# A change to a kernel

A Trainium2 kernel in raw Bass. Each change is traced through the code before it is run; then its result is given, and at the end why.

## The inputs

From the reference program:

~~~python
D_MODEL = 2048
BATCH = 1
SEQ = 256
DEPTH = 1
GDN_HEAD_DIM = 128
GDN_HEADS = D_MODEL // GDN_HEAD_DIM
GDN_WIDTH = GDN_HEADS * GDN_HEAD_DIM
CONV_K = 4
CHUNK = 64
SWA_HEAD_DIM = 64
SWA_Q_HEADS = D_MODEL // SWA_HEAD_DIM
SWA_KV_HEADS = SWA_Q_HEADS // 8
SWA_Q_WIDTH = SWA_Q_HEADS * SWA_HEAD_DIM
SWA_KV_WIDTH = SWA_KV_HEADS * SWA_HEAD_DIM
WINDOW = 128
N_BRANCH = 2
D_FF = 4 * D_MODEL
PROJ_SIZES = (3 * GDN_WIDTH, GDN_WIDTH, GDN_HEADS, GDN_HEADS, SWA_Q_WIDTH, SWA_KV_WIDTH, SWA_KV_WIDTH, N_BRANCH * D_MODEL)
D_IN = 3 * GDN_WIDTH + GDN_WIDTH + 2 * GDN_HEADS + SWA_Q_WIDTH + 2 * SWA_KV_WIDTH + N_BRANCH * D_MODEL
NORM_EPS = 1e-6
kernel_name = "hybrid_gdn_swa_gated_parallel_trunk"
_drawn_inputs = setup_inputs
def setup_inputs(seed: int = 0) -> dict:
    key = jax.random.key(seed)
    ks = jax.random.split(key, 16)
    f32 = jnp.float32
    nrm = lambda k, shape, scale: jax.random.normal(k, shape, f32) * scale
    dt = jnp.exp(jax.random.uniform(ks[5], (DEPTH, GDN_HEADS), f32, np.log(1e-3), np.log(1e-1)))
    return {
        "x": jax.random.normal(ks[0], (BATCH, SEQ, D_MODEL), f32),
        "norm1_g": 1.0 + nrm(ks[1], (DEPTH, D_MODEL), 0.02),
        "w_in": nrm(ks[2], (DEPTH, D_MODEL, D_IN), D_MODEL ** -0.5),
        "conv_w": nrm(ks[3], (DEPTH, CONV_K, 3 * GDN_WIDTH), CONV_K ** -0.5),
        "a_log": jnp.log(jax.random.uniform(ks[4], (DEPTH, GDN_HEADS), f32, 1.0, 16.0)),
        "dt_bias": dt + jnp.log(-jnp.expm1(-dt)),
        "gdn_norm_g": 1.0 + nrm(ks[6], (DEPTH, GDN_HEAD_DIM), 0.02),
        "attn_sinks": nrm(ks[7], (DEPTH, SWA_Q_HEADS), 0.5),
        "w_branch_gdn": nrm(ks[8], (DEPTH, GDN_WIDTH, D_MODEL), GDN_WIDTH ** -0.5),
        "w_branch_swa": nrm(ks[9], (DEPTH, SWA_Q_WIDTH, D_MODEL), SWA_Q_WIDTH ** -0.5),
        "w_out": nrm(ks[10], (DEPTH, D_MODEL, D_MODEL), D_MODEL ** -0.5),
        "norm2_g": 1.0 + nrm(ks[11], (DEPTH, D_MODEL), 0.02),
        "w_ff_up": nrm(ks[12], (DEPTH, D_MODEL, D_FF), D_MODEL ** -0.5),
        "w_ff_down": nrm(ks[13], (DEPTH, D_FF, D_MODEL), D_FF ** -0.5),
        "final_norm_g": 1.0 + nrm(ks[14], (D_MODEL,), 0.02),
    }
def setup_inputs(seed=0):
    import zlib
    import numpy as np
    out = dict(_drawn_inputs(seed))
    spreads = {}
    factors = {'norm1_g': 4.347,
     'gdn_norm_g': 8.0,
     'attn_sinks': 142.203,
     'norm2_g': 12.745,
     'final_norm_g': 21.416}
    for name, (base, spread) in spreads.items():
        noise = np.random.default_rng([zlib.crc32(name.encode()), seed]).standard_normal(out[name].shape)
        drawn = base * np.exp(spread * noise) if base else spread * noise
        out[name] = jnp.asarray(drawn.astype(out[name].dtype))
    for name, factor in factors.items():
        out[name] = (out[name] * factor).astype(out[name].dtype)
    return out
~~~

## The kernel

This version passes the check below. Parts that the changes do not touch are left out, as marked.

~~~python
from contextlib import ExitStack
import concourse.bass as bass
from concourse import mybir
import numpy as np
ALU = mybir.AluOpType
ACT = mybir.ActivationFunctionType
F32 = mybir.dt.float32
F32R = mybir.dt.float32r
AX_X = mybir.AxisListType.X
P = 128
T = 256
NT = T // P
# ... lines 13 to 15 left out
NB = 512
HG = 4
NG = 4
C = 64
NCH = T // C
U = NT * HG
HQ = 8
# ... lines 23 to 36 left out
CH_HALF = FF_UP * CPO + FF_DOWN * 2 * CPO
N_CHUNKS = CH_FF + 2 * CH_HALF
G, BETA, BHALF, K_OUT, Q_OUT, K_DEC, DCOL, CHDEC0, CHDEC1 = range(9)
M_AT, M_X, M_U, M_V, M_B0, M_B1, M_KQ = range(7)
ITEM_K, ITEM_Q, ITEM_V, ITEM_Z = range(4)
FRONT = {ITEM_K: 0, ITEM_Q: 1, ITEM_V: 25, ITEM_Z: 37}
BANK = {ITEM_K: 0, ITEM_Q: 2, ITEM_V: 2, ITEM_Z: 2}
TAPS = {ITEM_K: (0, 1, 2), ITEM_Q: (3, 5, 7), ITEM_V: (26, 28, 31)}
TANH = {ITEM_K: 3, ITEM_Q: 9, ITEM_V: 32}
SILU = {ITEM_K: 4, ITEM_Q: 10, ITEM_V: 33}
BACK = {ITEM_K: 10, ITEM_Q: 16, ITEM_V: 34}
# ... lines 48 to 56 stand in the diff
            return where.enter_context(nc.sbuf_tensor(name, shape, dt))
        def sem(name):
            return ctx.enter_context(nc.semaphore(name))
        masks = sb("masks_sb", [P, 5 * P + 12 * C])
        colp = sb("colp_sb", [P, 48 * 4 + 2 * KT + 3])
        rowp = sb("rowp_sb", [P, 128])
        stat = sb("stat", [P, 32])
        part = sb("part", [P, NT, 4])
        align = sb("align", [P, 208])
        raw = sb("raw", [P, RING, CK * NB])
        w_hi = sb("w_hi", [P, RING, CK * NB], F32R)
        w_lo = sb("w_lo", [P, RING, CK * NB], F32R)
        hT_hi = sb("hT_hi", [P, KT, T], F32R)
        hT_lo = sb("hT_lo", [P, KT, T], F32R)
        xres = sb("xres", [P, NT, D])
        kT = sb("kT", [P, 4, T])
        vs = sb("vs", [P, NT, 4 * C])
# ... lines 74 to 76 left out
        with ExitStack() as mixers:
            og_hi = sb("og_hi", [P, KT, T], F32R, mixers)
            og_lo = sb("og_lo", [P, KT, T], F32R, mixers)
            with ExitStack() as gdn:
                rawg = sb("rawg", [P, 4, NT, NB], where=gdn)
                cT = sb("cT", [P, HG, T], where=gdn)
# ... lines 83 to 86 left out
                zs = sb("zs", [P, HG, T], where=gdn)
                mats = sb("mats", [P, 7, U, C], where=gdn)
                solve = sb("solve", [P, U, 2, C], where=gdn)
                S = sb("S", [P, HG, P], where=gdn)
# ... lines 91 to 94 left out
            with ExitStack() as swa:
                os_hi = sb("os_hi", [P, KT, T], F32R, swa)
                os_lo = sb("os_lo", [P, KT, T], F32R, swa)
                gb = sb("gb", [P, NT, NB], where=swa)
                qfix = sb("qfix", [P, NT, NB], where=swa)
                qTs = sb("qTs", [P, 4, T], where=swa)
                kfix = sb("kfix", [P, T], where=swa)
                vfix = sb("vfix", [P, NT, C], where=swa)
                dist = sb("dist_sb", [P, 3 * P], where=swa)
                sbuf_s = sb("sbuf_s", [P, 2, 3 * P], where=swa)
                prob = sb("prob", [P, 2, 3 * P], where=swa)
                probT = sb("probT", [P, 2, 3 * P], where=swa)
                oS = sb("oS", [P, NT, NB], where=swa)
                slf = sb("slf", [P, 2, HQ], where=swa)
                r3 = sb("r3", [P, HQ, 3], where=swa)
                negm = sb("negm", [P, HQ, 2], where=swa)
                lsum = sb("lsum", [P, HQ, 2], where=swa)
                esink = sb("esink", [P, HQ, 2], where=swa)
        with ExitStack() as mlp:
            act_hi = sb("act_hi", [P, 32, T], F32R, mlp)
            act_lo = sb("act_lo", [P, 32, T], F32R, mlp)
# ... lines 116 to 119 left out
        J = ctx.enter_context(nc.psum_tensor("J", [P, 4, NB], F32))
        ident, tri, tri_swap, chunk_ones, ones = (masks[:, i * P:(i + 1) * P] for i in range(5))
        (tri64, eye64, low, upi, up, nlow1, nup1, *up_level) = (
            masks[:, 5 * P + i * C:5 * P + (i + 1) * C] for i in range(12))
# ... lines 124 to 175 left out
        dist_in, qfix_done, fix_done, q_T, qT_a, qT_d = (
            sem(n) for n in ("dist_in", "qfix_done", "fix_done", "q_T", "qT_a", "qT_d"))
        score_done, bias_done, max_link, negm_done, exps_done = (
            sem(n) for n in ("score_done", "bias_done", "max_link", "negm_done", "exps_done"))
        p_T, pT_copied, pv_done, l_link, oS_done = (sem(n) for n in ("p_T", "pT_copied", "pv_done", "l_link", "oS_done"))
# ... lines 181 to 187 left out
        def _(sp):
# ... lines 189 to 203 left out
            sp.dma_start(dist[:], dist_d).then_inc(dist_in, 16)
            stream(first_swa, OUT_FF * CPO // RING)
            sp.dma_start(fgain[:], fgain_d).then_inc(dist_in, 16)
# ... lines 207 to 212 left out
        def _(pe):
            mm, tr = nc.tensor.matmul, nc.tensor.transpose
# ... lines 215 to 254 left out
            def gdn_step(h, g):
# ... lines 256 to 265 left out
                for n in (ITEM_K, ITEM_Q, ITEM_V):
                    if h == BACK[n]:
# ... lines 268 to 271 left out
                        for t in range(NT):
                            for m in range(HG):
                                ins = tr(J[:, BANK[n] + t, m * P:(m + 1) * P], src[:, m, t * P:(t + 1) * P], ident)
                        ins.then_inc(back_T, 1)
                if h == TK or h == TQ:
# ... lines 277 to 279 left out
                    for t in range(NT):
                        for m in range(HG):
                            ins = tr(J[:, 2 * n + t, m * P:(m + 1) * P], src[:, t, m * P:(m + 1) * P], ident)
                    ins.then_inc(qk_T, 1)
                if h == ROWS:
                    pe.wait_ge(rows_rhs, 2 * g + 2)
                    pe.wait_ge(conv_tap, 9 * g + 6)
                    mm(J[:, 2], chunk_ones, mat(M_B0), start=True, stop=True)
                    mm(J[:, 3], chunk_ones, mat(M_B1), start=True, stop=True).then_inc(rows_done, 1)
                if h == KKQ:
# ... lines 290 to 292 left out
                    for bank in range(2):
                        for u in range(U):
                            t, hd = divmod(u, HG)
                            for ck in range(2):
                                c = 2 * t + ck
                                kc = kq[:, hd, c * P + ck * C:c * P + ck * C + C]
                                qc = kq[:, hd, c * P + (1 - ck) * C:c * P + (1 - ck) * C + C]
                                ins = mm(J[ck * C:ck * C + C, 2 + bank, u * C:(u + 1) * C], kc,
                                         qc if bank else kc, start=True, stop=True)
                    ins.then_inc(kkq_done, 1)
                def per_chunk(bank, lhs, rhs, done):
                    for u in range(U):
                        for ck in range(2):
                            r = slice(ck * C, ck * C + C)
                            ins = mm(J[r, bank, u * C:(u + 1) * C], lhs[r, u], rhs[r, u], start=True, stop=True)
# ... lines 308 to 330 left out
                for c in range(NCH):
                    t, ck = divmod(c, 2)
                    kr = slice(ck * C, ck * C + C)
                    if h == P1[c]:
# ... lines 335 to 337 left out
                        for hd in range(HG):
                            ins = mm(J[:, 0, hd * P:(hd + 1) * P], kq[:, hd, c * P:(c + 1) * P], S[:, hd],
                                     start=True, stop=True)
                        ins.then_inc(p1_done, 1)
                    if h == P2[c]:
# ... lines 343 to 345 left out
                        for hd in range(HG):
                            ins = mm(J[:, 1, hd * P:(hd + 1) * P], solve[kr, t * HG + hd].rearrange("p a c -> p (a c)"),
                                     RH[kr, hd * P:(hd + 1) * P], start=True, stop=True)
                        ins.then_inc(p2_done, 1)
                    if h == P3[c]:
                        pe.wait_ge(vo_done, NCH * g + (c + 1))
                        if c == 0:
                            pe.wait_ge(kdec_done, g + 1)
                        for hd in range(HG):
                            ins = mm(J[:, 2, hd * P:(hd + 1) * P], kn[kr, t, hd * P:(hd + 1) * P],
                                     VO[kr, hd * P:(hd + 1) * P], start=True, stop=True)
                        ins.then_inc(p3_done, 1)
                if h == OT:
                    pe.wait_ge(on_done, g + 1)
                    turn_group(qn, 0, o_T)
            def swa_step(h, j):
                if h == 3:
# ... lines 363 to 398 stand in the diff
                    pe.wait_ge(params_in, 48)
                    pe.wait_ge(wba_ready, 2)
                    for t in range(NT):
                        tok = slice(t * P, (t + 1) * P)
                        for kt in range(KT):
                            w = slice(kt * 32, (kt + 1) * 32)
                            o = J[:, 0, t * 32:(t + 1) * 32]
                            mm(o, hT_hi[:, kt, tok], wba_hi[:, w], start=(kt == 0), stop=False)
                            mm(o, hT_hi[:, kt, tok], wba_lo[:, w], start=False, stop=False)
                            ins = mm(o, hT_lo[:, kt, tok], wba_hi[:, w], start=False, stop=(kt == KT - 1))
                    ins.then_inc(ba_done, 1)
                if h == 32:
                    pe.wait_ge(g_ready, 3)
                    gall = sc[:, G].rearrange("p t h -> p (t h)")
                    for i, lhs in enumerate((tri, chunk_ones, tri_swap)):
                        mm(J[:, 1, i * 32:(i + 1) * 32], lhs, gall, start=True, stop=True)
                    mm(J[:, 1, 96:160], ones, sc[:, CHDEC0:CHDEC1 + 1].rearrange("p c t h -> p (c t h)"),
# ... lines 416 to 442 left out
            def kv_step(h):
                gdn_step(h, NG - 1)
                if h == 66:
                    pe.wait_ge(kv_a, 1)
                    pe.wait_ge(kv_d, 1)
                    for m in range(4):
                        for t in range(NT):
                            ins = tr(J[:, 2 + m // 2, (m % 2) * T + t * P:(m % 2) * T + (t + 1) * P],
                                     kdup[:, t, m * P:(m + 1) * P], ident)
# ... lines 452 to 510 left out
        def _(act):
            A = nc.scalar.activation
            def split(q, k):
# ... lines 514 to 519 left out
                A(w_hi[:, slot], raw[:, slot], ACT.Copy).then_inc(hi_ready, 1)
# ... lines 521 to 540 left out
            def squares(i, dst):
                w = slice(i * NB, (i + 1) * NB)
                for t in range(NT):
                    ins = A(dst[:, t, w], xres[:, t, w], ACT.Square, accum_out=part[:, t, i:i + 1])
# ... lines 545 to 559 left out
            def gdn_step(h, g):
# ... lines 561 to 566 left out
                for n in (ITEM_K, ITEM_Q, ITEM_V):
                    if h == FRONT[n]:
# ... lines 569 to 575 left out
                        for m in range(HG):
                            ins = A(dst[:, m], J[:, BANK[n] + m // 2, (m % 2) * T:(m % 2 + 1) * T], ACT.Copy,
# ... lines 578 to 583 left out
                for n, dst, dst3 in ((ITEM_K, kn, kn3), (ITEM_Q, qn, qn3)):
                    if h == BACK[n]:
                        act.wait_ge(back_T, 3 * g + (n + 1))
                        for u in range(U):
                            ins = A(dst3[:, u], J[:, BANK[n] + u // HG, (u % HG) * P:(u % HG + 1) * P], ACT.Square,
                                    accum_out=rg[:, 0 if n == ITEM_K else 1, u:u + 1])
                        ins.then_inc(nsq_done, 1)
                    if h == NORM[n]:
                        act.wait_ge(nr_done, 2 * g + (n + 1))
                        for u in range(U):
                            ins = A(dst3[:, u], J[:, BANK[n] + u // HG, (u % HG) * P:(u % HG + 1) * P], ACT.Copy,
                                    scale=rg[:, n, u:u + 1])
                        ins.then_inc(norm_done, 1)
                if h == TK:
                    act.wait_ge(qk_T, 2 * g + 1)
                    dst = kq[:, :, 0:T].rearrange("p h (a c) -> p h a c", a=4)[:, :, 0:4:3]
                    A(dst, J[:, 0].rearrange("p (h a c) -> p h a c", h=HG, a=2), ACT.Copy).then_inc(kq_a, 1)
                if h == TQ:
                    act.wait_ge(qk_T, 2 * g + 2)
                    for t in range(NT):
                        ins = A(kq[:, :, t * T + C:t * T + C + P], J[:, 2 + t].rearrange("p (h t) -> p h t", h=HG), ACT.Copy)
                    ins.then_inc(kq_a, 1)
                if h == ROWS:
                    act.wait_ge(arg_done, g + 1)
                    A(mat(M_X), mat(M_X), ACT.Exp)
                    A(mat(M_U), mat(M_U), ACT.Exp, scale=-1.0)
                    A(mat(M_B0), J[:, 3].rearrange("p (u c) -> p u c", u=U), ACT.Copy).then_inc(exp_done, 1)
                for lv in range(LEVELS):
                    if h == INV + 3 * lv:
                        act.wait_ge(vpass, LEVELS * g + (lv + 1))
                        A(mat(M_V), J[:, 0].rearrange("p (u c) -> p u c", u=U), ACT.Copy).then_inc(vcopy, 1)
                if h == QTM:
                    act.wait_ge(qt_done, g + 1)
                    for ck in range(2):
                        r = slice(ck * C, ck * C + C)
                        ins = A(solve[r, :, 1 - ck], J[r, 3].rearrange("p (u c) -> p u c", u=U), ACT.Copy)
                    ins.then_inc(qt_copied, 1)
                for c in range(NCH):
                    if h == P2[c]:
                        act.wait_ge(p2_done, NCH * g + (c + 1))
                        A(VO, J[:, 1], ACT.Copy).then_inc(vo_done, 1)
                for t in range(NT):
                    if h == P2[2 * t + 1] + 1:
                        act.wait_ge(o_done, NCH * g + (2 * t + 2))
                        for u in range(t * HG, (t + 1) * HG):
                            ins = A(cT2[:, u * P:(u + 1) * P], qn3[:, u], ACT.Square, accum_out=rg[:, 2, u:u + 1])
                        ins.then_inc(osq_done, 1)
                if h == OT:
                    for b in range(2):
                        act.wait_ge(og_f, 2 * g + (3 + b))
                        A(og_hi[:, bass.ds(g * HG + 2 * b, 2), :], cT[:, 2 * b:2 * b + 2], ACT.Copy).then_inc(og_hi_done, 1)
            def swa_step(h, j):
                if h == 0:
                    act.wait_ge(sq_d, 4)
                    act.wait_ge(sq_a, 4)
                    A(qfix[:], xres[:, :, bass.ds(j * NB, NB)], ACT.Copy).then_inc(qfix_done, 1)
# ... lines 640 to 658 stand in the diff
                        ins = A(os_hi[:, bass.ds(j * 4 + 2 * b, 2), :], J[:, b].rearrange("p (a t) -> p a t", a=2), ACT.Copy)
                    ins.then_inc(os_hi_done, 1)
            act.dma_start(masks[:, 0:P], masks_d[:, 0:P]).then_inc(ident_in, 16)
            act.dma_start(colp[:], colp_d).then_inc(colp_in, 16)
            act.wait_ge(colp_in, 16)
            for k in range(AHEAD):
                split(0, k)
                if k < 2:
                    turn(0, k)
            tb, e, l, ea = ba[:, 64:96], ba[:, 128:160], ba[:, 160:192], ba[:, 192:224]
            ba3 = ba[:, 0:64].rearrange("p (t b h) -> p t b h", t=NT, b=2)
            def decay_step(h):
                if h < 2 * 2 * 4 and h % 2 == 0:
                    i, t = divmod(h // 2, NT)
                    w = slice(i * NB, (i + 1) * NB)
                    act.wait_ge(x_in[i], 16)
                    A(nat1[:, t, w], xres[:, t, w], ACT.Square, accum_out=part[:, t, i:i + 1]).then_inc(ssq_x, 1)
                if h == 17:
                    act.wait_ge(params_in, 48)
                    A(wba_hi[:], w_ba_sb, ACT.Copy).then_inc(wba_ready, 1)
                if h == 20:
                    act.wait_ge(ba_link, 1)
                    A(tb.rearrange("p (t h) -> p t h", t=NT), ba3[:, :, 0], ACT.Tanh, scale=0.5)
                    A(ea, a_log, ACT.Exp).then_inc(ba_act, 1)
# ... lines 683 to 685 left out
                    A(e, e, ACT.Exp, scale=-1.0).then_inc(ba_act, 1)
                    act.wait_ge(ba_act, 3)
                    A(l, e, ACT.Ln, bias=1.0).then_inc(ba_act, 1)
                if h == 32:
                    act.wait_ge(decay_done, 1)
                    fl = lambda k: sc[:, k].rearrange("p t h -> p (t h)")
                    A(fl(K_OUT), J[:, 1, 0:32], ACT.Exp)
                    A(fl(DCOL), J[:, 1, 0:32], ACT.Copy)
                    A(fl(Q_OUT), J[:, 1, 64:96], ACT.Exp)
                    A(sc[:, CHDEC0:CHDEC1 + 1].rearrange("p c t h -> p (c t h)"), J[:, 1, 96:160], ACT.Exp).then_inc(ba_act, 1)
                    act.wait_ge(ba_link, 6)
                    A(fl(K_DEC), fl(K_DEC), ACT.Exp).then_inc(ba_act, 1)
# ... lines 698 to 702 left out
            def window(q0, jobs):
                for n in range(4):
                    def ops(n=n):
                        if isinstance(q0, int) and n == 0:
                            act.wait_ge(r_x, 3)
                        A(rawg[:, n, 0], acc[:, n % 2, 0], ACT.Copy, scale=row_scale(0, 0)).then_inc(rawg_a, 1)
# ... lines 709 to 713 left out
            def kv_step(h):
                gdn_step(h, NG - 1)
                if h == 66:
                    act.wait_ge(kv_T, 1)
                    for b in range(2):
                        ins = A(kT[:, 2 * b:2 * b + 2], J[:, 2 + b].rearrange("p (a t) -> p a t", a=2), ACT.Copy)
                    ins.then_inc(kT_done, 1)
            for n in range(5):
                def ops(n=n):
                    if n == 0:
                        act.wait_ge(front_T, 4 * NG - 3)
                        A(kdup[:, 0].rearrange("p (k d c) -> p k d c", k=4, d=2),
                          acc[:, 0, 0, 0:T].rearrange("p (k c) -> p k c", k=4).unsqueeze(2).broadcast_to([P, 4, 2, C]), ACT.Copy,
                          scale=row_scale(0, 0))
                        A(vs[:, 0], acc[:, 0, 0, T:2 * T], ACT.Copy, scale=row_scale(0, 0)).then_inc(kv_a, 1)
                    else:
                        A(xres[:, 0, (n - 1) * NB:n * NB], acc[:, n % 2, 0], ACT.Copy,
# ... lines 731 to 799 left out
        def _(dve):
            V = nc.vector
            tt, ts, stt = V.tensor_tensor, V.tensor_scalar, V.scalar_tensor_tensor
            def split(q, k):
# ... lines 804 to 807 left out
                tt(w_lo[:, slot], raw[:, slot], w_hi[:, slot].bitcast(F32), ALU.subtract).then_inc(lo_ready, 1)
# ... lines 809 to 826 left out
            def gdn_step(h, g):
                if h == 0:
# ... lines 829 to 832 left out
                    V.tensor_copy(cwg[:], conv_w[:, :, bass.ds(g * HG, HG), :]).then_inc(par_ready, 1)
# ... lines 834 to 839 left out
                for i, n, dst in ((0, ITEM_K, kn3), (1, ITEM_Q, qn3)):
                    if h == BACK[n] + 1:
                        dve.wait_ge(nsq_done, 2 * g + (i + 1))
                        f = (1.0, float(P))[i]
                        ts(rg[:, i], rg[:, i], f, 4 * EPS * f, ALU.mult, ALU.add).then_inc(nssq_done, 1)
                for n in (ITEM_K, ITEM_Q, ITEM_V):
# ... lines 846 to 857 left out
                    if h == SILU[n]:
                        dve.wait_ge(tanh_done, 4 * g + (n + 1))
                        dst, th = (qnT, vbT) if n == ITEM_Q else (cT[:], zs[:])
                        stt(out=dst, in0=th, scalar=1.0, in1=dst, op0=ALU.add, op1=ALU.mult).then_inc(silu_done, 1)
                if h == BACK[ITEM_V] + 1:
                    dve.wait_ge(back_T, 3 * g + 3)
                    for t in range(NT):
                        ins = tt(vb3[:, t * HG:(t + 1) * HG], J[:, 2 + t].rearrange("p (h e) -> p h e", h=HG),
                                 wide(scu(BHALF)[:, t * HG:(t + 1) * HG], P), ALU.mult)
                    ins.then_inc(vb_done, 1)
                if h == ROWS:
                    dve.wait_ge(rows_done, g + 1)
                    tt(mat(M_V), J[:, 2].rearrange("p (u c) -> p u c", u=U), wide(scu(DCOL), C), ALU.subtract).then_inc(x0_link, 1)
                    dve.wait_ge(x0_link, g + 1)
                    ts(mat(M_X), mat(M_V), 0.0, None, ALU.min)
                    ts(mat(M_U), mat(M_V), 0.0, None, ALU.max).then_inc(arg_done, 1)
                if h == TK:
                    dve.wait_ge(qk_T, 2 * g + 1)
                    dst = kq[:, :, T:2 * T].rearrange("p h (a c) -> p h a c", a=4)[:, :, 0:4:3]
                    V.tensor_copy(dst, J[:, 1].rearrange("p (h a c) -> p h a c", h=HG, a=2)).then_inc(kq_d, 1)
                if h == KKQ:
# ... lines 879 to 881 left out
                    tt(mat(M_V), kk, mat(M_V), ALU.mult)
                    tt(mat(M_AT), kk, mat(M_B1), ALU.mult)
                    tt(mat(M_KQ), kqp, mat(M_KQ), ALU.mult).then_inc(at_ready, 1)
                if h == KKQ + 1:
                    dve.wait_ge(at_ready, g + 1)
                    tt(mat(M_U), mat(M_AT), over(nup1, U), ALU.mult).then_inc(u0_ready, 1)
                    dve.wait_ge(u0_ready, 2 * g + 1)
                    tt(mat(M_U), mat(M_U), over(eye64, U), ALU.add).then_inc(u0_ready, 1)
                for lv in range(LEVELS):
                    if h == INV + 3 * lv + 1:
                        dve.wait_ge(zpass, LEVELS * g + (lv + 1))
                        tt(mat(M_X), mat(M_X), J[:, 1].rearrange("p (u c) -> p u c", u=U), ALU.subtract)
                        z = J[:, 0].rearrange("p (u c) -> p u c", u=U)
                        if lv < LEVELS - 1:
                            tt(mat(M_U), mat(M_U), z, ALU.subtract).then_inc(inv_done, 1)
                            continue
                        for ck in range(2):
                            r = slice(ck * C, ck * C + C)
                            ins = tt(solve[r, :, ck], mats[r, M_U], z[r], ALU.subtract)
                        ins.then_inc(inv_done, 1)
                        V.memset(S[:], 0.0).then_inc(s_ready, 1)
                for c in range(NCH):
                    t, ck = divmod(c, 2)
                    kr, qr = slice(ck * C, ck * C + C), slice((1 - ck) * C, (2 - ck) * C)
                    if h == P1[c]:
# ... lines 907 to 909 left out
                        for hd in range(HG):
                            ins = stt(out=RH[kr, hd * P:(hd + 1) * P], in0=J[kr, 0, hd * P:(hd + 1) * P],
                                      scalar=scg[kr, K_OUT, t, hd:hd + 1], in1=vb[kr, t, hd * P:(hd + 1) * P],
                                      op0=ALU.mult, op1=ALU.add)
                        ins.then_inc(rh_done, 1)
                    if h == P2[c]:
                        dve.wait_ge(vo_done, NCH * g + (c + 1))
                        for hd in range(HG):
                            ins = stt(out=qn[qr, t, hd * P:(hd + 1) * P], in0=J[qr, 0, hd * P:(hd + 1) * P],
                                      scalar=scg[qr, Q_OUT, t, hd:hd + 1], in1=VO[qr, hd * P:(hd + 1) * P],
                                      op0=ALU.mult, op1=ALU.add)
                        ins.then_inc(o_done, 1)
                    if h == P3[c]:
                        dve.wait_ge(p3_done, 3 * g + (c + 1))
                        dve.wait_ge(s_ready, NCH * g + (c + 1))
                        for hd in range(HG):
                            ins = stt(out=S[:, hd], in0=S[:, hd], scalar=scg[:, CHDEC0 + ck, t, hd:hd + 1],
                                      in1=J[:, 2, hd * P:(hd + 1) * P], op0=ALU.mult, op1=ALU.add)
                        ins.then_inc(s_ready, 1)
                if h == P2[-1] + 2:
                    dve.wait_ge(osq_done, 2 * g + 2)
                    ts(rg[:, 2], rg[:, 2], 4.0 / P, 4 * EPS, ALU.mult, ALU.add).then_inc(ossq_done, 1)
                if h == P2[-1] + 4:
                    dve.wait_ge(or_done, g + 1)
                    tt(qn3, qn3, wide(rg[:, 2], P), ALU.mult).then_inc(on_done, 1)
                if h == OT:
                    dve.wait_ge(o_T, g + 1)
                    for b in range(2):
# ... lines 938 to 940 left out
                        for a in range(2):
                            ins = stt(out=oo[:, :, a], in0=src[:, :, 1 - a], scalar=gdn_gain, in1=zz[:, :, a],
                                      op0=ALU.mult, op1=ALU.mult)
                        ins.then_inc(og_f, 1)
                    for b in range(2):
                        dve.wait_ge(og_hi_done, 2 * g + (b + 1))
                        heads = bass.ds(g * HG + 2 * b, 2)
                        tt(og_lo[:, heads, :], cT[:, 2 * b:2 * b + 2], og_hi[:, heads, :].bitcast(F32),
                           ALU.subtract).then_inc(og_lo_done, 1)
            def swa_step(h, j):
                if h == 0:
                    dve.wait_ge(kT_done, 1)
                    dve.wait_ge(kv_d, 1)
                    V.tensor_copy(kfix[:], kT[:, bass.ds(j, 1), :].rearrange("p a t -> p (a t)"))
                    V.tensor_copy(vfix[:], vs[:, :, bass.ds(j * C, C)])
                    V.tensor_copy(slf[:], rowp[:, 64:128].rearrange("p (a n) -> p a n", a=2)[:, :, bass.ds(j * HQ, HQ)]).then_inc(fix_done, 1)
# ... lines 957 to 989 stand in the diff
                        ins = tt(os_lo[:, bass.ds(j * 4 + 2 * b, 2), :], J[:, b].rearrange("p (a t) -> p a t", a=2),
                                 os_hi[:, bass.ds(j * 4 + 2 * b, 2), :].bitcast(F32), ALU.subtract)
                    ins.then_inc(os_lo_done, 1)
            def row_sums(k):
                dve.wait_ge(ssq_x, 4 * k + 8)
                V.tensor_reduce(stat[:, 0:2], part[:], AX_X, ALU.add).then_inc(sum_link, 1)
                dve.wait_ge(sum_link, k + 1)
                ts(stat[:, 0:2], stat[:, 0:2], 1.0 / D, EPS, ALU.mult, ALU.add).then_inc(sum_ready, 1)
            def turn_last(k, then=None):
                def job(h):
                    if h == 4 or h == 6:
# ... lines 1001 to 1016 left out
            def decay_step(h):
                if h == 15:
                    row_sums(0)
                if h == 17:
                    dve.wait_ge(wba_ready, 1)
                    tt(wba_lo[:], w_ba_sb, wba_hi[:].bitcast(F32), ALU.subtract).then_inc(wba_ready, 1)
                if h == 20:
                    dve.wait_ge(ba_done, 1)
                    for t in range(NT):
                        ins = ts(ba[:, t * 32:(t + 1) * 32], J[:, 0, t * 32:(t + 1) * 32], row_scale(0, t), None, ALU.mult)
                    ins.then_inc(ba_link, 1)
                    dve.wait_ge(ba_link, 1)
                    tt(a2.rearrange("p (t h) -> p t h", t=NT), ba3[:, :, 1], dt_bias.rearrange("p (t h) -> p t h", t=NT),
                       ALU.add).then_inc(ba_link, 1)
                    dve.wait_ge(ba_link, 2)
                    ts(mx, a2, 0.0, None, ALU.max).then_inc(ba_link, 1)
                    dve.wait_ge(ba_act, 4)
                    dve.wait_ge(ba_link, 3)
                    tt(mx, mx, l, ALU.add).then_inc(ba_link, 1)
                    dve.wait_ge(ba_link, 4)
                    stt(out=flat(G), in0=mx, scalar=-1.0, in1=ea, op0=ALU.mult, op1=ALU.mult).then_inc(g_ready, 1)
                    ts(flat(BETA), tb, 0.5, 0.5, ALU.mult, ALU.add)
                    ts(flat(BHALF), tb, 0.25, 0.25, ALU.mult, ALU.add).then_inc(ba_link, 1)
                    dve.wait_ge(g_ready, 1)
                    for ck in range(2):
                        ts(flat(CHDEC0 + ck), flat(G), chunk_sel[:, ck:ck + 1], None, ALU.mult).then_inc(g_ready, 1)
                if h == 32:
                    dve.wait_ge(ba_act, 5)
                    dve.wait_ge(ba_link, 5)
                    tt(flat(K_DEC), J[:, 1, 32:64], flat(DCOL), ALU.subtract).then_inc(ba_link, 1)
                    V.memset(S[:], 0.0).then_inc(og_f, 2)
                    stt(out=flat(K_OUT), in0=flat(K_OUT), scalar=-1.0, in1=flat(BETA), op0=ALU.mult, op1=ALU.mult
# ... lines 1049 to 1054 left out
            def window(q0, jobs):
                for n in range(4):
                    def ops(n=n):
                        if isinstance(q0, int) and n == 0:
                            dve.wait_ge(r_x, 3)
                        ts(rawg[:, n, 1], acc[:, n % 2, 1], row_scale(0, 1), None, ALU.mult).then_inc(rawg_d, 1)
# ... lines 1061 to 1065 left out
            for n in range(5):
                def ops(n=n):
                    if n == 0:
                        dve.wait_ge(front_T, 4 * NG - 3)
                        ts(kdup[:, 1].rearrange("p (k d c) -> p k d c", k=4, d=2),
                           acc[:, 0, 1, 0:T].rearrange("p (k c) -> p k c", k=4).unsqueeze(2).broadcast_to([P, 4, 2, C]),
                           row_scale(0, 1), None, ALU.mult)
                        ts(vs[:, 1], acc[:, 0, 1, T:2 * T], row_scale(0, 1), None, ALU.mult).then_inc(kv_d, 1)
                    else:
                        ts(xres[:, 1, (n - 1) * NB:n * NB], acc[:, n % 2, 1], row_scale(Q_SCALE, 1), None,
# ... lines 1076 to 1089 left out
            for j in range(4):
                q = j * 4 + OUT_MIX2 * 2
                def merge(j=j):
# ... lines 1093 to 1098 left out
                    tt(dst, dst, gb[:], ALU.add).then_inc(merged, 1)
# ... lines 1100 to 1149 left out
            dve.wait_ge(dist_in, 32)
# ... lines 1151 to 1157 left out
        def _(pool):
            tt, ts = nc.gpsimd.tensor_tensor, nc.gpsimd.tensor_scalar
            nc.gpsimd.memset(stat[:, 4:16], -0.5).then_inc(half_ready, 1)
            def row_factor(k):
                pool.wait_ge(sum_ready, k + 1)
                tt(stat[:, 16 + 2 * k:18 + 2 * k], stat[:, 0:2], stat[:, 4:6], ALU.pow).then_inc(r_x, 1)
# ... lines 1164 to 1166 left out
            for k, f in ((Q_SCALE, 0.125), (GATE_SCALE, 0.5)):
                ts(stat[:, 16 + 2 * k:18 + 2 * k], stat[:, 16:18], f, None, ALU.mult).then_inc(r_x, 1)
            def group(g):
                def power(i, wait, value, done):
                    pool.wait_ge(wait, value)
                    tt(rg[:, i], rg[:, i], stat[:, 8:16], ALU.pow).then_inc(done, 1)
                pool.wait_ge(par_ready, g + 1)
                tt(mat(M_B0), wide(scu(G), C), over(tri64, U), ALU.mult).then_inc(rows_rhs, 1)
                tt(mat(M_B1), wide(scu(BETA), C), over(eye64, U), ALU.mult).then_inc(rows_rhs, 1)
                power(0, nssq_done, 2 * g + 1, nr_done)
                pool.wait_ge(exp_done, g + 1)
                tt(mat(M_KQ), mat(M_X), over(upi, U), ALU.mult).then_inc(mask_done, 1)
                tt(mat(M_B1), mat(M_X), mat(M_B0), ALU.mult).then_inc(mask_done, 1)
                pool.wait_ge(mask_done, 5 * g + 2)
                tt(mat(M_B1), mat(M_B1), over(up, U), ALU.mult).then_inc(mask_done, 1)
                tt(mat(M_V), mat(M_U), over(low, U), ALU.mult).then_inc(mask_done, 1)
                power(1, nssq_done, 2 * g + 2, nr_done)
                pool.wait_ge(mask_done, 5 * g + 4)
                tt(mat(M_V), mat(M_V), wide(scu(BETA), C), ALU.mult).then_inc(mask_done, 1)
                pool.wait_ge(at_ready, g + 1)
                tt(mat(M_X), mat(M_V), over(nlow1, U), ALU.mult).then_inc(xu_link, 1)
                tt(mat(M_B0), mat(M_AT), over(up_level[0], U), ALU.mult).then_inc(bt_ready, 1)
                pool.wait_ge(xu_link, g + 1)
                tt(mat(M_X), mat(M_X), over(eye64, U), ALU.add).then_inc(x0_ready, 1)
                for lv in range(1, LEVELS):
                    if lv >= 2:
                        pool.wait_ge(vpass, LEVELS * g + (lv - 1))
                    tt(mat(M_B0 + lv % 2), mat(M_AT), over(up_level[lv], U), ALU.mult).then_inc(bt_ready, 1)
                    if lv == 1:
                        pool.wait_ge(qk_T, 2 * g + 1)
                        tt(kn3, kn3, wide(scu(K_DEC), P), ALU.mult).then_inc(kdec_done, 1)
# ... lines 1198 to 1282 left out
~~~

## The check

Each version is built for the chip and then run in the instruction-level simulator with its race detector on. The run must end, and the outputs must be finite and agree with the reference within bounds. A version can fail by a data race, a semaphore race, a deadlock, NaN or inf, wrong values, a read of memory that it has not written, or a refusal by the build. The simulator fills memory that was never written with NaN and refuses most reads of bytes that still belong to an earlier tile.

## Change 1, to the kernel above

~~~diff
--- before.py
+++ after.py
@@ -48,9 +48,8 @@
 NORM = {ITEM_K: 13, ITEM_Q: 19}
 ROWS, TK, TQ, KKQ, INV, QTM, OT = 11, 16, 21, 22, 25, 40, 63
 P1, P2, P3 = (40, 45, 50, 55), (42, 47, 52, 57), (44, 49, 54, None)
-SCORE = tuple(4 + 8 * s // 3 for s in range(8))
-PTURN = tuple(h + 5 for h in SCORE)
-PV = tuple(SCORE[s | 1] + 8 - (s + 1) % 2 for s in range(8))
+PAIRS = HQ // 2
+SCORE, EXPS, PTURN, PV = (4, 10, 16, 22), (6, 12, 18, 24), (10, 16, 22, 27), (16, 22, 27, 30)
 def hybrid_trunk(nc, x, weights, w_ba, colp_d, rowp_d, masks_d, dist_d, fgain_d, out):
     with ExitStack() as ctx:
         def sb(name, shape, dt=F32, where=ctx):
@@ -363,36 +362,41 @@
                     pe.wait_ge(qfix_done, j + 1)
                     pe.wait_ge(fix_done, j + 1)
                     turn_group(qfix, 0, q_T)
-                for s in range(HQ):
-                    r = slice((s % 2) * C, (s % 2) * C + C)
-                    pb = s % 2
-                    if h == SCORE[s]:
-                        if s == 0:
+                for i in range(PAIRS):
+                    if h == PV[i]:
+                        pe.wait_ge(pT_copied, PAIRS * j + (i + 1))
+                        if i:
+                            pe.wait_ge(oS_done, PAIRS * j + i)
+                        for pb in range(2):
+                            o = J[:, 2 + pb, 3 * P:4 * P]
+                            mm(o[:, 0:C], probT[:, pb, 0:P], vfix[:, 0], start=True, stop=True)
+                            mm(o[:, C:P], probT[:, pb, P:2 * P], vfix[:, 0], start=True, stop=False)
+                            ins = mm(o[:, C:P], probT[:, pb, 2 * P:3 * P], vfix[:, 1], start=False, stop=True)
+                        ins.then_inc(pv_done, 1)
+                for i in range(PAIRS):
+                    if h == PTURN[i]:
+                        pe.wait_ge(exps_done, PAIRS * j + (i + 1))
+                        if i:
+                            pe.wait_ge(pT_copied, PAIRS * j + i)
+                        for pb in range(2):
+                            for b in range(3):
+                                ins = tr(J[:, 2 + pb, b * P:(b + 1) * P], prob[:, pb, b * P:(b + 1) * P], ident)
+                        ins.then_inc(p_T, 1)
+                for i in range(PAIRS):
+                    if h == SCORE[i]:
+                        if i == 0:
                             pe.wait_ge(qT_a, j + 1)
                             pe.wait_ge(qT_d, j + 1)
                             pe.wait_ge(fix_done, j + 1)
-                        if s >= 2:
-                            pe.wait_ge(bias_done, HQ * j + (s - 1))
-                        mm(J[:, pb, 0:P], qTs[r, s // 2, 0:P], kfix[r, 0:P], start=True, stop=True)
-                        mm(J[:, pb, P:3 * P], qTs[r, s // 2, P:T], kfix[r, 0:T], start=True,
-                           stop=True).then_inc(score_done, 1)
-                    if h == PTURN[s]:
-                        pe.wait_ge(exps_done, HQ * j + (s + 1))
-                        if s:
-                            pe.wait_ge(pT_copied, HQ * j + s)
-                        for i in range(3):
-                            ins = tr(J[:, 2, i * P:(i + 1) * P], prob[:, pb, i * P:(i + 1) * P], ident)
-                        ins.then_inc(p_T, 1)
-                    if h == PV[s]:
-                        pe.wait_ge(pT_copied, HQ * j + (s + 1))
-                        if s and s % 2 == 0:
-                            pe.wait_ge(oS_done, HQ // 2 * j + s // 2)
-                        o = J[:, 3, (s % 4) * P:(s % 4 + 1) * P]
-                        mm(o[:, 0:C], probT[:, pb, 0:P], vfix[:, 0], start=True, stop=True)
-                        mm(o[:, C:P], probT[:, pb, P:2 * P], vfix[:, 0], start=True, stop=False)
-                        mm(o[:, C:P], probT[:, pb, 2 * P:3 * P], vfix[:, 1], start=False, stop=True).then_inc(pv_done, 1)
+                        else:
+                            pe.wait_ge(bias_done, PAIRS * j + i)
+                        for pb in range(2):
+                            r = slice(pb * C, pb * C + C)
+                            mm(J[:, pb, 0:P], qTs[r, i, 0:P], kfix[r, 0:P], start=True, stop=True)
+                            ins = mm(J[:, pb, P:3 * P], qTs[r, i, P:T], kfix[r, 0:T], start=True, stop=True)
+                        ins.then_inc(score_done, 1)
                 if h == 31:
-                    pe.wait_ge(oS_done, HQ // 2 * (j + 1))
+                    pe.wait_ge(oS_done, PAIRS * (j + 1))
                     turn_group(oS, 0, oS_T)
             def decay_step(h):
                 if h == 19:
@@ -640,19 +644,22 @@
                 if h == 3:
                     act.wait_ge(q_T, j + 1)
                     A(qTs[:, 0:2], J[:, 0].rearrange("p (a t) -> p a t", a=2), ACT.Copy).then_inc(qT_a, 1)
-                for s in range(HQ):
-                    pb = s % 2
-                    if h == SCORE[s]:
-                        act.wait_ge(negm_done, HQ * j + (s + 1))
-                        if s >= 2:
-                            act.wait_ge(p_T, HQ * j + (s - 1))
-                        A(prob[:, pb, 0:P], sbuf_s[:, pb, 0:P], ACT.Exp, bias=negm[:, s, 0:1], accum_out=lsum[:, s, 0:1])
-                        A(prob[:, pb, P:3 * P], sbuf_s[:, pb, P:3 * P], ACT.Exp, bias=negm[:, s, 1:2],
-                          accum_out=lsum[:, s, 1:2])
-                        A(esink[:, s], negm[:, s], ACT.Exp, bias=slf[:, 1, s:s + 1]).then_inc(exps_done, 1)
-                    if h == PTURN[s]:
-                        act.wait_ge(p_T, HQ * j + (s + 1))
-                        A(probT[:, pb], J[:, 2, 0:3 * P], ACT.Copy).then_inc(pT_copied, 1)
+                for i in range(PAIRS):
+                    if h == EXPS[i]:
+                        act.wait_ge(negm_done, PAIRS * j + (i + 1))
+                        if i:
+                            act.wait_ge(p_T, PAIRS * j + i)
+                        for pb in range(2):
+                            s = 2 * i + pb
+                            A(prob[:, pb, 0:P], sbuf_s[:, pb, 0:P], ACT.Exp, bias=negm[:, s, 0:1], accum_out=lsum[:, s, 0:1])
+                            A(prob[:, pb, P:3 * P], sbuf_s[:, pb, P:3 * P], ACT.Exp, bias=negm[:, s, 1:2],
+                              accum_out=lsum[:, s, 1:2])
+                            ins = A(esink[:, s], negm[:, s], ACT.Exp, bias=slf[:, 1, s:s + 1])
+                        ins.then_inc(exps_done, 1)
+                for i in range(PAIRS):
+                    if h == PTURN[i]:
+                        act.wait_ge(p_T, PAIRS * j + (i + 1))
+                        A(probT[:], J[:, 2:4, 0:3 * P], ACT.Copy).then_inc(pT_copied, 1)
                 if h == 31:
                     act.wait_ge(oS_T, j + 1)
                     for b in range(2):
@@ -957,33 +964,38 @@
                 if h == 3:
                     dve.wait_ge(q_T, j + 1)
                     V.tensor_copy(qTs[:, 2:4], J[:, 1].rearrange("p (a t) -> p a t", a=2)).then_inc(qT_d, 1)
-                for s in range(HQ):
-                    pb = s % 2
-                    if h == SCORE[s]:
-                        dve.wait_ge(score_done, HQ * j + (s + 1))
-                        if s == 0:
-                            dve.wait_ge(fix_done, j + 1)
-                            dve.wait_ge(dist_in, 16)
-                        if s >= 2:
-                            dve.wait_ge(exps_done, HQ * j + (s - 1))
-                        stt(out=sbuf_s[:, pb], in0=dist[:], scalar=slf[:, 0, s:s + 1], in1=J[:, pb, 0:3 * P],
-                            op0=ALU.mult, op1=ALU.add).then_inc(bias_done, 1)
-                        dve.wait_ge(bias_done, HQ * j + (s + 1))
-                        V.tensor_reduce(r3[:, s], sbuf_s[:, pb].rearrange("p (a k) -> p a k", a=3), AX_X, ALU.max).then_inc(max_link, 1)
-                        dve.wait_ge(max_link, j * (2 * HQ) + (2 * s + 1))
-                        tt(r3[:, s, 1:2], r3[:, s, 1:2], r3[:, s, 2:3], ALU.max).then_inc(max_link, 1)
-                        dve.wait_ge(max_link, j * (2 * HQ) + (2 * s + 2))
-                        ts(negm[:, s], r3[:, s, 0:2], slf[:, 1, s:s + 1], -1.0, ALU.max, ALU.mult).then_inc(negm_done, 1)
-                    if h == PV[s] and s % 2:
-                        i, pair = s // 2, slice(s - 1, s + 1)
-                        dve.wait_ge(pv_done, HQ * j + (s + 1))
+                for i in range(PAIRS):
+                    pair = slice(2 * i, 2 * i + 2)
+                    if h == PV[i]:
+                        dve.wait_ge(pv_done, PAIRS * j + (i + 1))
                         tt(lsum[:, pair], lsum[:, pair], esink[:, pair], ALU.add).then_inc(l_link, 1)
                         dve.wait_ge(l_link, j * HQ + (2 * i + 1))
                         V.reciprocal(lsum[:, pair], lsum[:, pair]).then_inc(l_link, 1)
                         dve.wait_ge(l_link, j * HQ + (2 * i + 2))
-                        tt(oS[:, :, (s - 1) * C:(s + 1) * C].rearrange("p t (s c) -> p s t c", s=2),
-                           J[:, 3, (s - 1) % 4 * P:((s - 1) % 4 + 2) * P].rearrange("p (s t c) -> p s t c", s=2, t=NT),
+                        tt(oS[:, :, 2 * i * C:(2 * i + 2) * C].rearrange("p t (s c) -> p s t c", s=2),
+                           J[:, 2:4, 3 * P:4 * P].rearrange("p s (t c) -> p s t c", t=NT),
                            lsum[:, pair].unsqueeze(3).broadcast_to([P, 2, NT, C]), ALU.mult).then_inc(oS_done, 1)
+                for i in range(PAIRS):
+                    pair = slice(2 * i, 2 * i + 2)
+                    if h == SCORE[i]:
+                        dve.wait_ge(score_done, PAIRS * j + (i + 1))
+                        if i == 0:
+                            dve.wait_ge(fix_done, j + 1)
+                            dve.wait_ge(dist_in, 16)
+                        else:
+                            dve.wait_ge(exps_done, PAIRS * j + i)
+                        for pb in range(2):
+                            ins = stt(out=sbuf_s[:, pb], in0=dist[:], scalar=slf[:, 0, 2 * i + pb:2 * i + pb + 1],
+                                      in1=J[:, pb, 0:3 * P], op0=ALU.mult, op1=ALU.add)
+                        ins.then_inc(bias_done, 1)
+                        dve.wait_ge(bias_done, PAIRS * j + (i + 1))
+                        V.tensor_reduce(r3[:, pair], sbuf_s[:].rearrange("p s (a k) -> p s a k", a=3), AX_X, ALU.max).then_inc(max_link, 1)
+                        dve.wait_ge(max_link, j * HQ + (2 * i + 1))
+                        tt(r3[:, pair, 1:2], r3[:, pair, 1:2], r3[:, pair, 2:3], ALU.max).then_inc(max_link, 1)
+                        dve.wait_ge(max_link, j * HQ + (2 * i + 2))
+                        for n in (2 * i, 2 * i + 1):
+                            ins = ts(negm[:, n], r3[:, n, 0:2], slf[:, 1, n:n + 1], -1.0, ALU.max, ALU.mult)
+                        ins.then_inc(negm_done, 1)
                 if h == 31:
                     dve.wait_ge(os_hi_done, j + 1)
                     for b in range(2):
~~~

### Trace

**1. The hunks.**
- Constants: eight per-head slots become four pair slots. `SCORE` (4,10,16,22), `EXPS` (6,12,18,24), `PTURN` (10,16,22,27), `PV` (16,22,27,30), `PAIRS` = 4.
- PE: the order inside a step becomes PV, PTURN, SCORE. Transposes go to `J[:, 2 + pb, 0:384]`, PV outputs to `J[:, 2 + pb, 384:512]`, scores to banks 0 and 1. `score_done`, `p_T` and `pv_done` rise once a pair.
- ACT: exps move to `EXPS[i]`, once a pair. One copy reads `J[:, 2:4, 0:3 * P]` into all of `probT`.
- DVE: the PV block comes first and reads `J[:, 2:4, 3 * P:4 * P]`. The SCORE block handles two heads at once.

**2. Program order for one j.**
- PE: h4 S0; h10 T0, S1; h16 V0, T1, S2; h22 V1, T2, S3; h27 V2, T3; h30 V3; h31 turn of `oS`.
- ACT: h6 E0; h10 C0; h12 E1; h16 C1; h18 E2; h22 C2; h24 E3; h27 C3.
- DVE: h4 B0; h10 B1; h16 O0, B2; h22 O1, B3; h27 O2; h30 O3.

S is score, T transposes, V the PV matmuls, E exps, C the `probT` copy, B bias and max, O the `oS` scaling.

**3. Semaphore counts.** `score_done`, `bias_done`, `negm_done`, `exps_done`, `p_T`, `pT_copied`, `pv_done` and `oS_done` each rise 4 times a j, matching `PAIRS * j`. `max_link` rises twice a pair, 8 a j, matching `j * HQ + (2 * i + 1)`: for j=1, i=0 the waits are 9 and 10. `l_link` is unchanged at 8 a j. The wait at h31 is `PAIRS * (j + 1)` = 4, as `HQ // 2` gave. Each semaphore has one incrementing engine. Waits on these counts outside `swa_step` would lie in left-out lines.

**4. Can the waits form a cycle?** With j=0: S0, B0, E0, T0 (exps 1), S1 (bias 1), C0 (p_T 1), B1 (score 2, exps 1), E1 (negm 2, p_T 1), V0 (pT_copied 1), T1 (exps 2, pT_copied 1), S2 (bias 2), O0 (pv 1), B2 (score 3, exps 2), C1, E2, V1 (pT_copied 2, oS 1), T2, S3, O1, B3, C2, E3, V2, T3, O2, C3, V3 (pT_copied 4, oS 3), O3. Every wait is met by an earlier entry, so no deadlock arises, provided the left-out step loop reaches h=30, which it does since h31 is handled.

**5. Banks 0 and 1.** S(i) overwrites what B(i−1) read; `pe.wait_ge(bias_done, PAIRS * j + i)` orders it, the increment sitting on the second `stt` of a FIFO queue. S0 follows the reads of the q turn through `qT_a` and `qT_d`. The turn at h31 waits `oS_done` = 4, and O3 follows B3 on DVE. These banks are ordered.

The scores of pb=0 use partitions 0–63 and pb=1 use 64–127, now issued back to back. The Trainium skill, "PSUM — Partial Sum Buffer", forbids different row tiles in one bank at once; here they write banks 0 and 1, apart.

**6. SBUF reuse.**
- `sbuf_s`: B(i) waits `exps_done` ≥ 4j+i, covering E(i−1) on both halves.
- `prob`: E(i) waits `p_T` ≥ 4j+i, covering T(i−1).
- `probT`: C(i) waits `p_T` ≥ 4j+i+1. T(i) follows V(i−1) on PE, and matmuls complete in program order, so V(i−1) has finished reading.
- `lsum`, `esink`: O(i) waits `pv_done`, which chains through C(i), T(i) and `exps_done`.
- `r3`, `negm`: the `bias_done` and `max_link` waits separate each read from its write.

All of these close. Every byte read of `prob`, `probT` and `r3[:, pair]` is written first in the same pair.

**7. Shapes and values.** `probT[:]` is [P,2,384], as is `J[:, 2:4, 0:384]`; the step of one 2 KiB bank stays in the partition. `r3[:, pair]` is [P,2,3] from [P,2,3,128]. The `oS` view and the PSUM view are both [P,2,2,64], with s ↔ bank 2+pb ↔ head 2i+pb, and only one input lies in PSUM. `qTs[r, i]` equals the old `qTs[r, s // 2]`.

Written-bits in V: the second matmul starts its group on columns 448–511 and the third accumulates at once, with no other `start=True` in that bank between. T(i+1) afterwards clears bits of the bank, not data, so columns 384–511 survive for O(i). The values are right if the banks are accessed in turn.

**8. Banks 2 and 3: who meets whom?** In the passing version bank 2 held only transposes (PE writes, ACT reads) and bank 3 only PV outputs (PE writes, DVE reads). Now each bank holds both. The Trainium skill, "PSUM — Partial Sum Buffer", states that two different engines in one bank and quadrant collide even on disjoint columns, reads against reads included. All accesses here cover 128 partitions.

V(i) against C(i): `pe.wait_ge(pT_copied, PAIRS * j + (i + 1))` orders it. V(i) against O(i−1): `pe.wait_ge(oS_done, PAIRS * j + i)` orders it. T(i) against C(i−1): ordered by `pT_copied`.

**9. T(i+1) against O(i).** At h16, j=0, PE issues V0 and raises `pv_done` to 1. DVE passes `dve.wait_ge(pv_done, 1)`, runs the add and the reciprocal, then reads `J[:, 2:4, 384:512]`. PE meanwhile runs T1 after only two waits:

`pe.wait_ge(exps_done, PAIRS * j + (i + 1))` and `pe.wait_ge(pT_copied, PAIRS * j + i)`.

Does `exps_done` ≥ 2 imply O0 has finished? E1 waits `negm_done` ≥ 2 from B1, which precedes O0 on DVE. It does not. `pT_copied` ≥ 1 comes from C0, earlier still. In the other direction, O0 waits only `pv_done` and `l_link`, and `pv_done` = 1 is raised before T1 in PE order. So the six transposes T1, writing `J[:, 2 + pb, 0:384]`, are unordered with the DVE read of the same banks. The first wait on `oS_done` ≥ 1 is at V1, h22, after T1.

The same pair recurs at h22 (T2 with O1: E2 needs B2, which follows O0 but precedes O1) and at h27 (T3 with O2). At h30 no transposes follow V3.

**10. C(i+1) against O(i).** C1 waits `p_T` ≥ 2 and reads columns 0–383 of banks 2 and 3 on ACT. ACT has seen `negm_done` = 2 only, from before O0. O0 waits on nothing from C1. ScalarE and VectorE reads of the same banks are therefore unordered too, again for C2/O1 and C3/O2.

**11. Weighing.** Counts, shapes, first writes and values close, and no cycle exists. No space is added. The open fault is bank sharing: PE writes T1 and ACT reads C1 in banks 2 and 3 with nothing ordering them against the DVE read O0. The byte ranges are disjoint, so the fault is a bank conflict and not stale data; the missing order is present in every schedule from j=0, h16. The forecast is a failure by a PSUM bank conflict, reported as a data race.

Verdict before the run: it fails with a data race (chance of passing: 12 in 100).

### Result

The version failed with a data race.

~~~text
PsumBankConflict: PSUM bank conflict (core 0): DVE READ(J) and the earlier PE WRITE(J) both use PSUM bank 6, partitions 0-31, and nothing orders them: the earlier instruction is PE instruction #3945 and engine DVE is only synchronized with PE instructions through #3942.
Prior Instruction I-2983 :  PE Matmult out=[dt.float32@J_set+1280:[[2048, 128], [1, 128]]] in=[dt.float32@masks_sb_set:[[1408, 128], [1, 128]], dt.float32@prob_set+256:[[768, 128], [1, 128]]] start_tensor_calc=True stop_tensor_calc=True is_transpose=True tile_size=(128, 128) tile_position=(0, 0) 
Current Instruction I-10788 : DVE TensorTensor wait:S[l_link]>=R[DVE_tmp_10733] out=[dt.float32@oS_set:[[1024, 128], [64, 2], [512, 2], [1, 64]]] in=[dt.float32@J_set+1408:[[2048, 128], [512, 2], [1, 128]], dt.float32@lsum_set:[[16, 128], [1, 4], [0, 64]]] op=AluOpType.mult  update:S[oS_done]++1
~~~

## Trying a fix

Step 9 found this: PE #3945 is the third pb=0 transpose of T1 (`J_set+1280`, columns 256-383 of `J[:, 2]`, bank 6), and I-10788 is O0's read. DVE is synchronized only through #3942, V0's last matmul. T(i) must wait for O(i-1), which also orders step 10's copies.

~~~diff
--- before.py
+++ after.py
@@ -379,4 +379,5 @@
                         if i:
                             pe.wait_ge(pT_copied, PAIRS * j + i)
+                            pe.wait_ge(oS_done, PAIRS * j + i)
                         for pb in range(2):
                             for b in range(3):
~~~

With `oS_done` at 4j+i, T(i) follows O(i-1), and C(i) follows it through `p_T`. O(i-1) needs only V(i-1), which PE issues before T(i), so the printed waits form no cycle. The new risk is that PE now waits on a DVE block of its own step: a left-out weight-stream wait could close a cycle, though the ring's lead makes that unlikely. T0 is covered by the wait at h31. Step 7's arithmetic stands. Chance of passing: 89 in 100.

The patched version passed the check.

The run confirms that the added `oS_done` wait removes the conflict and closes no cycle in the left-out stream waits, about which the forecast guessed; the patched version was not run on a chip. The patch cures the fault and gives up the overlap of T(i) with O(i-1). "O(i-1) needs only V(i-1)" is too narrow: it also waits on DVE's own `l_link`, and it stands behind B(i) in DVE's queue, which needs S(i) and E(i-1). PE issues S(i) before T(i), and T(i) already waits for E(i), so this closes no cycle either. The older `oS_done` wait at `PV[i]` is now redundant, since T(i) precedes V(i) on PE.

## Why change 1 failed

The rule stands in the Trainium skill, "PSUM — Partial Sum Buffer": two engines that access one bank and quadrant at the same time collide even on disjoint columns, so a chip can raise the collision error and return wrong reads. Before the change bank 2 of `J` held transposes for ACT and bank 3 the PV outputs for DVE, so transposes needed no wait on `oS_done`.

The trace in hindsight. Step 9 decided it: it set T1 against O0 at h16 and showed that neither `exps_done` nor `pT_copied` implies that O0 has finished. One line of step 6 names the wrong waits for `negm`: the ACT read of it is ordered by `negm_done`, not by `bias_done` or `max_link`. The waits that step 6 names for `sbuf_s` and `prob` exist only for i > 0. At i = 0 of a later j the order comes from PE's wait on `oS_done` at h31, then S0, `score_done`, B0 and `negm_done`. Step 10's second fault, C(i+1) against O(i), follows from the code, but no run shows it alone, since the message names only the PE write and the DVE read. In the patched version the copy comes after O(i) through `p_T`. Steps 3 and 4 rested on left-out lines, the outside waits and the step loop; the patched version, with the same constants and increments, ran to the end in the simulator.

To carry over. When a change moves a matmul output into the free columns of a PSUM bank already in use, list every PE, ACT and DVE access to that bank and find a semaphore chain between each pair on different engines that shares a quadrant of 32 partitions, since disjoint columns do not separate them.
